# Ordering of the Vector engine's rotary scratch between the query and key passes of the retention layer

A Trainium2 kernel in raw Bass, reviewed for correctness before it was run.

## The reference

~~~python
import math
import jax, jax.numpy as jnp
from jax import lax
import numpy as np
D_MODEL = 1024
BATCH = 1
SEQ = 512
DEPTH = 2
N_MIXERS = 2
N_MLA_LAYERS = (DEPTH + 1) // 2
N_DIFF_LAYERS = DEPTH // 2
MLA_NOPE = 128
MLA_ROPE = 64
MLA_V = 128
MLA_HEADS = D_MODEL // MLA_V
MLA_Q_LORA = 384
MLA_KV_LORA = 256
MLA_ROPE_THETA = 10000.0
DIFF_HEAD_DIM = 64
DIFF_HEADS = D_MODEL // (2 * DIFF_HEAD_DIM)
DIFF_ROT_DIM = DIFF_HEAD_DIM // 4
ROPE_THETA = 500000.0
D_FF = 4 * D_MODEL
Q_BLOCK = 128
DEEPNORM_ALPHA = (2 * DEPTH) ** 0.25
DEEPNORM_BETA = (8 * DEPTH) ** -0.25
LN_EPS = 1e-5
RMS_EPS = 1e-6
def _layernorm(x, g, b):
    xf = x.astype(jnp.float32)
    mu = jnp.mean(xf, axis=-1, keepdims=True)
    var = jnp.mean(jnp.square(xf - mu), axis=-1, keepdims=True)
    y = (xf - mu) * lax.rsqrt(var + LN_EPS) * g.astype(jnp.float32) + b.astype(jnp.float32)
    return y.astype(x.dtype)
def _rmsnorm(x, g):
    xf = x.astype(jnp.float32)
    y = xf * lax.rsqrt(jnp.mean(jnp.square(xf), axis=-1, keepdims=True) + RMS_EPS)
    return (y * g.astype(jnp.float32)).astype(x.dtype)
def _rope(x, positions, theta):
    d = x.shape[-1]
    inv_freq = theta ** (-jnp.arange(0, d, 2, dtype=jnp.float32) / d)
    ang = positions.astype(jnp.float32)[:, :, None] * inv_freq
    cos = jnp.cos(ang)[:, :, None, :]
    sin = jnp.sin(ang)[:, :, None, :]
    xf = x.astype(jnp.float32)
    x1, x2 = xf[..., : d // 2], xf[..., d // 2:]
    out = jnp.concatenate([x1 * cos - x2 * sin, x2 * cos + x1 * sin], axis=-1)
    return out.astype(x.dtype)
def _partial_rope(x, positions, rot_dim, theta):
    return jnp.concatenate([_rope(x[..., :rot_dim], positions, theta), x[..., rot_dim:]], axis=-1)
def _to_blocks(t):
    b, s = t.shape[0], t.shape[1]
    return t.reshape(b, s // Q_BLOCK, Q_BLOCK, *t.shape[2:]).swapaxes(0, 1)
def _from_blocks(t):
    n, b, qb = t.shape[0], t.shape[1], t.shape[2]
    return t.swapaxes(0, 1).reshape(b, n * qb, *t.shape[3:])
def _causal_probs(q_blk, k, q_start, scale):
    s = jnp.einsum('bqhd,bkhd->bhqk', q_blk, k).astype(jnp.float32) * scale
    q_idx = q_start + jnp.arange(q_blk.shape[1])
    k_idx = jnp.arange(k.shape[1])
    s = jnp.where(k_idx[None, :] <= q_idx[:, None], s, -jnp.inf)
    return jax.nn.softmax(s, axis=-1)
def _mla(x, positions, w_dq, q_norm, w_uq, w_dkv, kv_norm, w_ukv, w_o):
    b, s, _ = x.shape
    h = MLA_HEADS
    cq = _rmsnorm(x @ w_dq, q_norm)
    q = (cq @ w_uq).reshape(b, s, h, MLA_NOPE + MLA_ROPE)
    q = jnp.concatenate([q[..., :MLA_NOPE], _rope(q[..., MLA_NOPE:], positions, MLA_ROPE_THETA)], axis=-1)
    ckv = x @ w_dkv
    c_kv = _rmsnorm(ckv[..., :MLA_KV_LORA], kv_norm)
    k_pe = _rope(ckv[..., None, MLA_KV_LORA:], positions, MLA_ROPE_THETA)
    kv = (c_kv @ w_ukv).reshape(b, s, h, MLA_NOPE + MLA_V)
    k = jnp.concatenate([kv[..., :MLA_NOPE], jnp.broadcast_to(k_pe, (b, s, h, MLA_ROPE))], axis=-1)
    v = kv[..., MLA_NOPE:]
    scale = (MLA_NOPE + MLA_ROPE) ** -0.5
    starts = jnp.arange(s // Q_BLOCK) * Q_BLOCK
    def block(args):
        q_blk, start = args
        p = _causal_probs(q_blk, k, start, scale)
        return jnp.einsum('bhqk,bkhd->bqhd', p.astype(v.dtype), v)
    o = _from_blocks(lax.map(block, (_to_blocks(q), starts)))
    return o.reshape(b, s, h * MLA_V) @ w_o
def _diff_attn(x, positions, w_qkv, lq1, lk1, lq2, lk2, subln, w_o, lambda_init):
    b, s, _ = x.shape
    h, dh = DIFF_HEADS, DIFF_HEAD_DIM
    q, k, v = jnp.split(x @ w_qkv, 3, axis=-1)
    q = _partial_rope(q.reshape(b, s, 2 * h, dh), positions, DIFF_ROT_DIM, ROPE_THETA).reshape(b, s, h, 2, dh)
    k = _partial_rope(k.reshape(b, s, 2 * h, dh), positions, DIFF_ROT_DIM, ROPE_THETA).reshape(b, s, h, 2, dh)
    v = v.reshape(b, s, h, 2 * dh)
    k1, k2 = k[..., 0, :], k[..., 1, :]
    lam = (jnp.exp(jnp.sum(lq1.astype(jnp.float32) * lk1.astype(jnp.float32)))
           - jnp.exp(jnp.sum(lq2.astype(jnp.float32) * lk2.astype(jnp.float32)))
           + lambda_init)
    scale = dh ** -0.5
    starts = jnp.arange(s // Q_BLOCK) * Q_BLOCK
    def block(args):
        q_blk, start = args
        p1 = _causal_probs(q_blk[..., 0, :], k1, start, scale)
        p2 = _causal_probs(q_blk[..., 1, :], k2, start, scale)
        a = p1 - lam * p2
        return jnp.einsum('bhqk,bkhd->bqhd', a.astype(v.dtype), v)
    o = _from_blocks(lax.map(block, (_to_blocks(q), starts)))
    o = _rmsnorm(o, subln) * (1.0 - lambda_init)
    return o.reshape(b, s, h * 2 * dh) @ w_o
def _sqrelu_mlp(x, w_up, w_down):
    return jnp.square(jax.nn.relu(x @ w_up)) @ w_down
def first_inputs(seed: int = 0) -> dict:
    key = jax.random.key(seed)
    ks = jax.random.split(key, 24)
    f32 = jnp.float32
    nrm = lambda k, shape, scale: jax.random.normal(k, shape, f32) * scale
    na, nd, L = N_MLA_LAYERS, N_DIFF_LAYERS, DEPTH
    x = jax.random.normal(ks[0], (BATCH, SEQ, D_MODEL), f32)
    offsets = jax.random.randint(ks[1], (BATCH, 1), 0, 4096, dtype=jnp.int32)
    positions = (jnp.arange(SEQ, dtype=jnp.int32)[None, :] + offsets).astype(jnp.int32)
    return {
        "x": x,
        "positions": positions,
        "ln_mix_g": 1.0 + nrm(ks[2], (L, D_MODEL), 0.02),
        "ln_mix_b": nrm(ks[3], (L, D_MODEL), 0.02),
        "mla_w_dq": nrm(ks[4], (na, D_MODEL, MLA_Q_LORA), D_MODEL ** -0.5),
        "mla_q_norm": 1.0 + nrm(ks[5], (na, MLA_Q_LORA), 0.02),
        "mla_w_uq": nrm(ks[6], (na, MLA_Q_LORA, MLA_HEADS * (MLA_NOPE + MLA_ROPE)), MLA_Q_LORA ** -0.5),
        "mla_w_dkv": nrm(ks[7], (na, D_MODEL, MLA_KV_LORA + MLA_ROPE), D_MODEL ** -0.5),
        "mla_kv_norm": 1.0 + nrm(ks[8], (na, MLA_KV_LORA), 0.02),
        "mla_w_ukv": nrm(ks[9], (na, MLA_KV_LORA, MLA_HEADS * (MLA_NOPE + MLA_V)), MLA_KV_LORA ** -0.5),
        "mla_w_o": nrm(ks[10], (na, MLA_HEADS * MLA_V, D_MODEL), DEEPNORM_BETA * (MLA_HEADS * MLA_V) ** -0.5),
        "diff_w_qkv": nrm(ks[11], (nd, D_MODEL, 3 * DIFF_HEADS * 2 * DIFF_HEAD_DIM), D_MODEL ** -0.5),
        "diff_lambda_q1": nrm(ks[12], (nd, DIFF_HEAD_DIM), 0.1),
        "diff_lambda_k1": nrm(ks[13], (nd, DIFF_HEAD_DIM), 0.1),
        "diff_lambda_q2": nrm(ks[14], (nd, DIFF_HEAD_DIM), 0.1),
        "diff_lambda_k2": nrm(ks[15], (nd, DIFF_HEAD_DIM), 0.1),
        "diff_subln": 1.0 + nrm(ks[16], (nd, 2 * DIFF_HEAD_DIM), 0.02),
        "diff_w_o": nrm(ks[17], (nd, DIFF_HEADS * 2 * DIFF_HEAD_DIM, D_MODEL), DEEPNORM_BETA * D_MODEL ** -0.5),
        "ln_ffn_g": 1.0 + nrm(ks[18], (L, D_MODEL), 0.02),
        "ln_ffn_b": nrm(ks[19], (L, D_MODEL), 0.02),
        "ffn_w_up": nrm(ks[20], (L, D_MODEL, D_FF), D_MODEL ** -0.5),
        "ffn_w_down": nrm(ks[21], (L, D_FF, D_MODEL), DEEPNORM_BETA * D_FF ** -0.5),
    }
def first_block(x, positions, ln_mix_g, ln_mix_b, mla_w_dq, mla_q_norm, mla_w_uq, mla_w_dkv,
              mla_kv_norm, mla_w_ukv, mla_w_o, diff_w_qkv, diff_lambda_q1, diff_lambda_k1,
              diff_lambda_q2, diff_lambda_k2, diff_subln, diff_w_o, ln_ffn_g, ln_ffn_b,
              ffn_w_up, ffn_w_down):
    for i in range(DEPTH):
        j = i // N_MIXERS
        if i % N_MIXERS == 0:
            m = _mla(x, positions, mla_w_dq[j], mla_q_norm[j], mla_w_uq[j], mla_w_dkv[j],
                     mla_kv_norm[j], mla_w_ukv[j], mla_w_o[j])
        else:
            lambda_init = 0.8 - 0.6 * math.exp(-0.3 * i)
            m = _diff_attn(x, positions, diff_w_qkv[j], diff_lambda_q1[j], diff_lambda_k1[j],
                           diff_lambda_q2[j], diff_lambda_k2[j], diff_subln[j], diff_w_o[j],
                           lambda_init)
        x = _layernorm(DEEPNORM_ALPHA * x + m, ln_mix_g[i], ln_mix_b[i])
        x = _layernorm(DEEPNORM_ALPHA * x + _sqrelu_mlp(x, ffn_w_up[i], ffn_w_down[i]),
                       ln_ffn_g[i], ln_ffn_b[i])
    return x
CHUNK = 64
FOX_HEADS = 8
FOX_HEAD_DIM = D_MODEL // FOX_HEADS
RET_HEADS = 4
RET_QK_DIM = D_MODEL // RET_HEADS
RET_V_DIM = 2 * D_MODEL // RET_HEADS
D_FF_2 = -(-8 * D_MODEL // (3 * 256)) * 256
ROPE_BASE = 10000.0
EPS = 1e-6
N_FOX_LAYERS = (DEPTH + 1) // 2
N_RET_LAYERS = DEPTH // 2
def rmsnorm(x, g):
    xf = x.astype(jnp.float32)
    y = xf * lax.rsqrt(jnp.mean(xf * xf, axis=-1, keepdims=True) + EPS)
    return (y * g.astype(jnp.float32)).astype(x.dtype)
def forgetting_attention(h, w_in, b_f, w_out):
    B, S, _ = h.shape
    H, dh = FOX_HEADS, FOX_HEAD_DIM
    proj = h @ w_in
    q = proj[..., :D_MODEL].reshape(B, S, H, dh).transpose(0, 2, 1, 3)
    k = proj[..., D_MODEL:2 * D_MODEL].reshape(B, S, H, dh).transpose(0, 2, 1, 3)
    v = proj[..., 2 * D_MODEL:3 * D_MODEL].reshape(B, S, H, dh).transpose(0, 2, 1, 3)
    log_f = jax.nn.log_sigmoid((proj[..., 3 * D_MODEL:] + b_f).astype(jnp.float32))
    c = jnp.cumsum(log_f, axis=1).transpose(0, 2, 1)
    nb = S // Q_BLOCK
    qb = q.reshape(B, H, nb, Q_BLOCK, dh).transpose(2, 0, 1, 3, 4)
    cb = c.reshape(B, H, nb, Q_BLOCK).transpose(2, 0, 1, 3)
    pos = jnp.arange(S)
    qpos = pos.reshape(nb, Q_BLOCK)
    scale = dh ** -0.5
    def block(args):
        qi, ci, pi = args
        s = jnp.einsum('bhqd,bhkd->bhqk', qi, k).astype(jnp.float32) * scale
        s = s + (ci[..., :, None] - c[:, :, None, :])
        s = jnp.where(pi[:, None] >= pos[None, :], s, -jnp.inf)
        p = jax.nn.softmax(s, axis=-1).astype(v.dtype)
        return jnp.einsum('bhqk,bhkd->bhqd', p, v)
    o = lax.map(block, (qb, cb, qpos))
    o = o.transpose(1, 0, 3, 2, 4).reshape(B, S, H * dh)
    return o @ w_out
def rotate(t, cos, sin):
    half = t.shape[-1] // 2
    t1, t2 = t[..., :half], t[..., half:]
    return jnp.concatenate([t1 * cos - t2 * sin, t1 * sin + t2 * cos], axis=-1)
def retention(h, w_in, w_out):
    B, S, _ = h.shape
    H, dk, dv, C = RET_HEADS, RET_QK_DIM, RET_V_DIM, CHUNK
    N = S // C
    proj = h @ w_in
    q = proj[..., :D_MODEL].reshape(B, S, H, dk)
    k = proj[..., D_MODEL:2 * D_MODEL].reshape(B, S, H, dk)
    v = proj[..., 2 * D_MODEL:4 * D_MODEL].reshape(B, S, H, dv)
    g = proj[..., 4 * D_MODEL:]
    half = dk // 2
    inv = ROPE_BASE ** (-jnp.arange(half, dtype=jnp.float32) / half)
    ang = jnp.arange(S, dtype=jnp.float32)[:, None] * inv[None, :]
    cos, sin = jnp.cos(ang)[:, None, :], jnp.sin(ang)[:, None, :]
    q = rotate(q.astype(jnp.float32), cos, sin)
    k = rotate(k.astype(jnp.float32), cos, sin) * (dk ** -0.5)
    v = v.astype(jnp.float32)
    log_gamma = jnp.log(jnp.asarray(1.0 - 2.0 ** (-5.0 - np.arange(H)), dtype=jnp.float32))
    idx = jnp.arange(C, dtype=jnp.float32)
    d_intra = jnp.exp(log_gamma[:, None, None] * jnp.abs(idx[:, None] - idx[None, :]))
    q_decay = jnp.exp(log_gamma[:, None] * (idx[None, :] + 1.0))
    k_decay = jnp.exp(log_gamma[:, None] * (C - 1.0 - idx[None, :]))
    chunk_decay = jnp.exp(log_gamma * C)
    to_chunks = lambda t: t.reshape(B, N, C, H, t.shape[-1]).transpose(1, 0, 3, 2, 4)
    qc, kc, vc = to_chunks(q), to_chunks(k), to_chunks(v)
    def step(state, inp):
        qi, ki, vi = inp
        a = jnp.einsum('bhid,bhjd->bhij', qi, ki) * d_intra
        inner = jnp.einsum('bhij,bhjv->bhiv', a, vi)
        cross = jnp.einsum('bhid,bhdv->bhiv', qi, state) * q_decay[None, :, :, None]
        new_state = state * chunk_decay[None, :, None, None] + jnp.einsum(
            'bhjd,bhjv->bhdv', ki * k_decay[None, :, :, None], vi)
        return new_state, inner + cross
    state0 = jnp.zeros((B, H, dk, dv), jnp.float32)
    _, y = lax.scan(step, state0, (qc, kc, vc))
    y = y.transpose(1, 0, 3, 2, 4).reshape(B, S, H, dv)
    mu = jnp.mean(y, axis=-1, keepdims=True)
    var = jnp.mean(jnp.square(y - mu), axis=-1, keepdims=True)
    y = ((y - mu) * lax.rsqrt(var + EPS)).reshape(B, S, H * dv).astype(h.dtype)
    return (jax.nn.silu(g) * y) @ w_out
def swiglu(h, w_in, w_out):
    gu = h @ w_in
    return (jax.nn.silu(gu[..., :D_FF_2]) * gu[..., D_FF_2:]) @ w_out
def second_inputs(seed: int = 0) -> dict:
    key = jax.random.key(seed)
    ks = jax.random.split(key, 12)
    f32 = jnp.float32
    x = jax.random.normal(ks[0], (BATCH, SEQ, D_MODEL), f32)
    norm_mix = 1.0 + 0.02 * jax.random.normal(ks[1], (DEPTH, D_MODEL), f32)
    norm_ffn = 1.0 + 0.02 * jax.random.normal(ks[2], (DEPTH, D_MODEL), f32)
    fox_w_in = jax.random.normal(ks[3], (N_FOX_LAYERS, D_MODEL, 3 * D_MODEL + FOX_HEADS), f32) * D_MODEL ** -0.5
    fox_b_f = 3.0 + 0.5 * jax.random.normal(ks[4], (N_FOX_LAYERS, FOX_HEADS), f32)
    fox_w_out = jax.random.normal(ks[5], (N_FOX_LAYERS, D_MODEL, D_MODEL), f32) * D_MODEL ** -0.5
    ret_w_in = jax.random.normal(ks[6], (N_RET_LAYERS, D_MODEL, 6 * D_MODEL), f32) * D_MODEL ** -0.5
    ret_w_out = jax.random.normal(ks[7], (N_RET_LAYERS, 2 * D_MODEL, D_MODEL), f32) * (2 * D_MODEL) ** -0.5
    ffn_w_in = jax.random.normal(ks[8], (DEPTH, D_MODEL, 2 * D_FF_2), f32) * D_MODEL ** -0.5
    ffn_w_out = jax.random.normal(ks[9], (DEPTH, D_FF_2, D_MODEL), f32) * D_FF_2 ** -0.5
    final_norm = 1.0 + 0.02 * jax.random.normal(ks[10], (D_MODEL,), f32)
    return {"x": x, "norm_mix": norm_mix, "norm_ffn": norm_ffn,
            "fox_w_in": fox_w_in, "fox_b_f": fox_b_f, "fox_w_out": fox_w_out,
            "ret_w_in": ret_w_in, "ret_w_out": ret_w_out,
            "ffn_w_in": ffn_w_in, "ffn_w_out": ffn_w_out, "final_norm": final_norm}
def second_block(x, norm_mix, norm_ffn, fox_w_in, fox_b_f, fox_w_out, ret_w_in, ret_w_out,
              ffn_w_in, ffn_w_out, final_norm):
    for i in range(DEPTH):
        h = rmsnorm(x, norm_mix[i])
        j = i // N_MIXERS
        if i % N_MIXERS == 0:
            x = x + forgetting_attention(h, fox_w_in[j], fox_b_f[j], fox_w_out[j])
        else:
            x = x + retention(h, ret_w_in[j], ret_w_out[j])
        h = rmsnorm(x, norm_ffn[i])
        x = x + swiglu(h, ffn_w_in[i], ffn_w_out[i])
    return rmsnorm(x, final_norm)
def setup_inputs(seed=0):
    out = dict(first_inputs(seed))
    for name, value in second_inputs(seed + 1).items():
        if name != "x":
            out[name + "_2"] = value
    return out
def reference(
    x, positions, ln_mix_g, ln_mix_b, mla_w_dq, mla_q_norm, mla_w_uq, mla_w_dkv, mla_kv_norm,
    mla_w_ukv, mla_w_o, diff_w_qkv, diff_lambda_q1, diff_lambda_k1, diff_lambda_q2,
    diff_lambda_k2, diff_subln, diff_w_o, ln_ffn_g, ln_ffn_b, ffn_w_up, ffn_w_down, norm_mix_2,
    norm_ffn_2, fox_w_in_2, fox_b_f_2, fox_w_out_2, ret_w_in_2, ret_w_out_2, ffn_w_in_2,
    ffn_w_out_2, final_norm_2,
):
    x = first_block(
        x, positions, ln_mix_g, ln_mix_b, mla_w_dq, mla_q_norm, mla_w_uq, mla_w_dkv,
        mla_kv_norm, mla_w_ukv, mla_w_o, diff_w_qkv, diff_lambda_q1, diff_lambda_k1,
        diff_lambda_q2, diff_lambda_k2, diff_subln, diff_w_o, ln_ffn_g, ln_ffn_b, ffn_w_up,
        ffn_w_down,
    )
    return second_block(
        x, norm_mix_2, norm_ffn_2, fox_w_in_2, fox_b_f_2, fox_w_out_2, ret_w_in_2, ret_w_out_2,
        ffn_w_in_2, ffn_w_out_2, final_norm_2,
    )
_drawn_inputs = setup_inputs
def setup_inputs(seed=0):
    import zlib
    import numpy as np
    out = dict(_drawn_inputs(seed))
    spreads = {}
    factors = {'mla_q_norm': 8.0,
     'mla_kv_norm': 8.0,
     'diff_lambda_q2': 8.0,
     'diff_subln': 5.651,
     'final_norm_2': 23.687,
     'norm_ffn_2': 2.692,
     'norm_mix_2': 2.89}
    for name, (base, spread) in spreads.items():
        noise = np.random.default_rng([zlib.crc32(name.encode()), seed]).standard_normal(out[name].shape)
        drawn = base * np.exp(spread * noise) if base else spread * noise
        out[name] = __import__('jax').numpy.asarray(drawn.astype(out[name].dtype))
    for name, factor in factors.items():
        out[name] = (out[name] * factor).astype(out[name].dtype)
    return out
~~~

## The kernel before

This version failed with a data race:

~~~text
RaceCondition: Single-core race (core 0)
WRITE(work) without proper synchronization with prior op READ(work) which is DVE instruction #1538, but this WRITE is only synchronized with DVE instructions through #1537.
Prior Instruction I-13695 : DVE TensorTensor out=[dt.float32@work_set+512:[[11520, 128], [1, 512]]] in=[dt.float32@work_set+10496:[[11520, 128], [1, 512]], dt.float32@work_set+9984:[[11520, 128], [1, 512]]] op=AluOpType.add  update:S[ret_q_roped]++1
Current Instruction I-13699 : DVE TensorScalarPtr out=[dt.float32@work_set+10496:[[11520, 128], [1, 512]]] in=[dt.float32@bank2_set:[[512, 128], [1, 512]], 0.0625, dt.float32@tokbuf_set+3584:[[4096, 128], [1, 512]]] op0=AluOpType.mult reverse0=False op1=AluOpType.mult reverse1=False apply_transpose=False is_tensor_scalar_addr=False is_scalar_tensor_tensor=True is_tensor_tensor_scan=False negate_second_output=False  update:S[ret_k_in]++1
~~~

Parts that the change does not touch are left out, as marked.

~~~python
import math
from contextlib import ExitStack
import concourse.bass as bass
import numpy as np
from concourse import mybir
F32 = mybir.dt.float32
F32R = mybir.dt.float32r
I32 = mybir.dt.int32
ACT = mybir.ActivationFunctionType
ALU = mybir.AluOpType
AX = mybir.AxisListType.X
P = 128
T = 512
TT = T // P
D = 1024
KC = D // P
PAIRS = 4
NOPE, ROPE, MV = 128, 64, 128
QL, KVL = 384, 256
FF = 4096
G1 = FF // 256
FF2 = 2816
G2 = FF2 // 256
RH, RDK, RDV = 4, 256, 512
ALPHA = 4 ** 0.25
LN_EPS, RMS_EPS = 1e-5, 1e-6
LAMBDA_INIT = 0.8 - 0.6 * math.exp(-0.3)
MLA_SCALE = (NOPE + ROPE) ** -0.5
DIFF_SCALE = 64 ** -0.5
FOX_SCALE = 128 ** -0.5
RET_SCALE = RDK ** -0.5
SLOT = 3 * 384 + 2 * 512
MASKED = -1e30
TWO_PI = (6.28125, 0.0019340515136718750, 2 * math.pi - 6.28125 - 0.0019340515136718750)
ROUND = 12582912.0
ROWS = {}
for _name, _n in (("mla_q_norm", 3), ("mla_kv_norm", 2), ("diff_subln", 1)):
    ROWS[_name] = (sum(n for _, n in ROWS.values()), _n)
NROWS = sum(n for _, n in ROWS.values())
PLAIN_SCORES = [(q, [(q, 0, 0)]) for q in range(TT)]
DIFF_SCORES = [(1, [(0, 0, 384), (2, 0, 0)]), (4, [(0, 1, 384), (2, 1, 0)]), (2, [(1, 0, 0), (1, 1, 256)]),
               (0, [(3, 0, 0)]), (3, [(3, 1, 0)])]
TURN_AT = {0: (0, 0), 1: (1, 0), 3: (1, 384), 2: (2, 0)}
TURNED = {kb: 512 * b + c for kb, (b, c) in TURN_AT.items()}
PACKED = {q: P * (q * (q + 1) // 2) for q in range(TT)}
# ... lines 46 to 56 left out
LAST_BANKS = (4, 5, 6, 7, 0, 1, 2, 3)
# ... lines 58 to 123 left out
UNITS, BLOCKS = plan()
NU = len(UNITS)
INDEX = {name: n for n, (name, _) in enumerate(UNITS)}
BLOCK = {b: n + 1 for n, b in enumerate(BLOCKS)}
UNIT_DONE = {}
# ... lines 129 to 134 left out
HEADS = 2 * PAIRS
ONCE_PER_HEAD = {"q_in": HEADS, "k_in": HEADS, "o_hi": HEADS, "o_lo": HEADS, "row_rec": TT * HEADS, "values": HEADS,
                 "turned": 3 * HEADS, "turned_in": 3 * HEADS, "probs": TT * HEADS, "v_in": TT * PAIRS, "acc": KC * PAIRS}
SHARED = [
# ... lines 139 to 148 left out
COUNTED = {f"{stage}_{event}": (f"{kind}_{event}", total * n)
# ... lines 150 to 164 left out
def memory(nc, ctx, dram):
    def sb(name, shape, dt=F32):
        return ctx.enter_context(nc.sbuf_tensor(name, shape, dt))
    m = Memory(nc, dram)
    sems = {}
    def sem(name):
        name = COUNTED.get(name, (name, 0))[0]
        if name not in sems:
            sems[name] = ctx.enter_context(nc.semaphore(name))
# ... lines 174 to 177 left out
    m.bank = [ctx.enter_context(nc.psum_tensor(f"bank{n}", [P, 512], F32)) for n in range(8)]
# ... lines 179 to 524 left out
def pe_pairs(m, pe, t, before_q=None):
# ... lines 526 to 530 left out
    def step(i, ps, project, attend):
# ... lines 532 to 550 left out
        if first and t == "mla":
            q_bank, k_bank, v_bank, rotated_bank = (u0, b[4]), (u1, o_bank), (b[2], b[3]), b[1]
        elif first:
            k_bank, v_bank = (u1, b[3]), (o_bank, u1)
        def queries(j):
            if first:
                pass
            elif j == 1:
                left("q_in", 2, 1)
            elif ps[0] == 1:
                left_before("v_in", TT, TT)
            elif ps[0] > 1:
                output_added(5)
            if t == "mla":
# ... lines 565 to 571 left out
        def keys(j):
            if first:
                pass
            elif j == 1:
                left("k_in", 2, 1)
            elif ps[0] == 1:
                left_before("v_in", TT, TT)
            elif ps[0] > 1:
                output_added(6)
            if t == "mla":
# ... lines 582 to 592 left out
        def values(tile):
            if tile == 0 and t != "mla":
                pe_weights(m, pe, unit("v"), i)
            if tile == 0 and not first:
                left("pe_in", 1, 1) if t == "mla" else left("q_in", 2, 2)
            elif tile == 2 and not (first and t == "mla"):
                left("k_in", 2, 1 if first else 2)
            out = v_bank[tile // 2][:, 256 * (tile % 2):256 * (tile % 2) + 256]
# ... lines 601 to 634 left out
        def attention(j):
            c = per_head(j)
            pe_turn(m, pe, t, c)
            if j == 1:
                pe.wait_ge(*m.upto("diff_o_taken" if t == "diff" else f"{t}_o_lo", c(1, 0)))
            elif ps[0] > 1:
                output_added(7)
            else:
# ... lines 643 to 666 left out
        if first and t != "mla":
            before_q()
            keys(0), gates[0]()
        elif project:
            queries(0), keys(0)
        if attend:
# ... lines 673 to 798 left out
def pe_retention(m, pe):
    s, b, mm, nc = m.sem, m.bank, m.nc.tensor.matmul, m.nc
    h = (m.h_hi, m.h_lo)
    def step(i, hs, project, attend):
# ... lines 803 to 807 left out
        def features(x, j):
# ... lines 809 to 811 left out
            if x == "k" and not first:
                left("q_in", 2, j + 1)
            elif not first:
                left_before("g_in", 2 * TT, 2 * TT)
            bank = b[2 + j] if first and x == "k" else b[j]
            pe_features(m, bank[:, :], weight(m, names, 2048, KC), j * P, h, KC)
        def tokens(x, half):
            names = [f"ret.{x}{half}{n}" for n in hs]
            pe_weights(m, pe, names, i)
            for t in range(TT):
                if x == "v" and half == 0:
                    if t < 2:
                        left("q_in" if first else "k_in", 2, t + 1)
                    elif hs[0] > 1:
                        pe.wait_ge(*m.upto("ret_acc", along(i, [KC * (n - 2) + KC for n in hs])))
                else:
# ... lines 828 to 859 left out
        def output():
            left_before("o_lo", 4, 4)
            for half in range(2):
                names = [f"ret.o{half}{n - 1}" for n in hs]
                pe_weights(m, pe, names, i)
                for n in range(4):
                    if half and project:
                        left_before("acc", KC, n + 1)
                    elif n >= 2 and project:
                        left("g_in", 2 * TT, TT + n + 1)
                    bank = b[4 + n] if project else b[LAST_BANKS[4 * half + n]]
# ... lines 871 to 991 left out
def act_pairs(m, act, t):
    s, b, run = m.sem, m.bank, m.nc.scalar.activation
    u0, u1, o_bank = b[5], b[6], b[7]
    def step(i, ps, project, attend):
# ... lines 996 to 1061 left out
        if project:
# ... lines 1063 to 1068 left out
            if t == "mla" and attend:
                split([f"mla.p{p + 1}" if p < PAIRS - 1 else f"mla.o{p}" for p in ps])
            elif attend:
                last = [f"{t}.o{p - 1}" for p in ps]
                split(after(last, 1))
# ... lines 1074 to 1222 left out
ROPE_STEPS = 8
# ... lines 1224 to 1296 left out
def dve_add_block(m, dve, t, n, bank, names, part, i, steps, first, sums=False):
# ... lines 1298 to 1302 left out
    if sums:
        v.scalar_tensor_tensor(out=x, in0=x, scalar=1.0, in1=bank[:, :], op0=ALU.mult, op1=ALU.add,
                               accum_out=m.x_sum[:, n:n + 1]).then_inc(s(f"{t}_acc"), 1)
    elif first and t in POST_NORMED:
        v.scalar_tensor_tensor(out=x, in0=x, scalar=ALPHA, in1=bank[:, :], op0=ALU.mult, op1=ALU.add).then_inc(s(f"{t}_acc"), 1)
    else:
# ... lines 1309 to 1360 left out
POST_NORMED = ("mla", "ffn0", "diff", "ffn1")
def dve_pairs(m, dve, t, end):
    s, b, v = m.sem, m.bank, m.nc.vector
    u0, u1, o_bank = b[5], b[6], b[7]
    def step(i, ps, project, attend):
# ... lines 1366 to 1408 left out
        def take(x, j):
# ... lines 1410 to 1412 left out
            if ps[0] == 0 and t == "mla" and j == 1:
                bank = b[{"q": 4, "k": 7}[x]]
            elif ps[0] == 0 and t != "mla":
                bank = b[{"q": (0, 1), "k": (6, 3)}[x][j]]
            if t == "diff":
# ... lines 1418 to 1421 left out
                    dve.wait_ge(*m.upto(f"diff_{x}_in", along(i, n)))
                steps = f"diff_{x}_steps"
                v.scalar_tensor_tensor(out=turned, in0=bank[:, :], scalar=scale, in1=m.rope_cos[:, :],
                                       op0=ALU.mult, op1=ALU.mult).then_inc(s(steps), 1)
                v.stream_shuffle(swapped, bank[:, :], ROT_SWAP).then_inc(s(steps), 1)
                dve.wait_ge(*m.upto(steps, along(i, [3 * a + 2 for a in n])))
                v.scalar_tensor_tensor(out=swapped, in0=swapped, scalar=scale, in1=m.rope_sin[:, :], op0=ALU.mult, op1=ALU.mult).then_inc(s(steps), 1)
                dve.wait_ge(*m.upto(steps, along(i, [3 * a + 3 for a in n])))
                v.tensor_tensor(out[:, j, :], turned, swapped, ALU.add).then_inc(s(f"diff_{x}_in"), 1)
                return
            if t == "fox":
                v.tensor_scalar(out[:, j, :], bank[:, :], FOX_SCALE if x == "q" else 1.0, None, ALU.mult).then_inc(s(f"fox_{x}_in"), 1)
                return
            rows = m.rb_q if x == "q" else m.rb[:, :]
            scale = 1.0 if x == "k" else MLA_SCALE
            v.scalar_tensor_tensor(out=out[:, j, :], in0=bank[:, :], scalar=scale, in1=rows, op0=ALU.mult, op1=ALU.mult)\
                .then_inc(s(f"{t}_{x}_in"), 1)
        def take_rotated():
            dve.wait_ge(*m.upto("blocks_done", block_done(i, unit("q"), "pe")))
            if ps[0]:
                dve.wait_ge(*m.upto("mla_pe_in", along(i, ps)))
            src = u0 if ps[0] else b[1]
            v.scalar_tensor_tensor(out=m.tmp[:, 2, :], in0=src[:, :], scalar=MLA_SCALE, in1=m.rb_q, op0=ALU.mult, op1=ALU.mult)\
                .then_inc(s("mla_pe_scaled"), 1)
            dve.wait_ge(*m.upto("mla_pe_scaled", along(i, [p + 1 for p in ps])))
            dve_rotate(m, dve, m.q_pe, m.tmp[:, 2, :], m.tmp[:, 0, :], m.tmp[:, 1, :], "mla_pe_steps",
                       lambda n: along(i, [6 * p + n for p in ps])).then_inc(s("mla_pe_in"), 1)
        def head_low(j):
            dve.wait_ge(*m.upto(f"{t}_o_hi", per_head(j)(1, 1)))
            src = m.tmp[:, 2, :] if t == "diff" else o_bank[:, :]
            v.tensor_tensor(m.act_lo[:, 5 + j, :], src, m.act_hi[:, 5 + j, :].bitcast(F32), ALU.subtract).then_inc(s(f"{t}_o_lo"), 1)
        def head_rstd(j):
            if t == "diff" and attend:
                dve.wait_ge(*m.upto("diff_sub_std", per_head(j)(1, 1)))
                dve_rstd(m, dve, "diff_sub", per_head(j)(1, 1))
        def head_norm(j):
            dve.wait_ge(*m.upto("diff_sub_spread", per_head(j)(1, 1)))
            dve.wait_ge(*m.upto("diff_o_raw", per_head(j)(1, 1)))
            v.scalar_tensor_tensor(out=m.tmp[:, 2, :], in0=m.tmp[:, 0, :], scalar=m.lam[:, 6:7], in1=o_bank[:, :],
                                   op0=ALU.mult, op1=ALU.mult).then_inc(s("diff_o_taken"), 1)
            head_low(j)
        if t == "fox" and ps[0] == 0:
            dve_fox_gates(m, dve, take)
        if t == "mla" and ps[0] == 0:
            dve.wait_ge(*m.upto("lat_rows", 2))
        if project and ps[0] == 0 and t == "diff":
            take("q", 0), take("q", 1), take("k", 0)
        elif project and not (t == "fox" and ps[0] == 0):
            take("q", 0), take("k", 0)
        if t == "mla" and not attend:
            take_rotated()
        if attend:
            if t != "diff":
                head_low(0)
            maxima(1), normalize(1)
        head_rstd(0)
        if project and not (t != "mla" and ps[0] == 0):
            take("q", 1)
            if t != "diff":
                take("k", 1)
        if project and attend and t == "mla":
            take_rotated()
        if attend:
            if t == "diff":
                head_norm(0)
            if t != "diff":
                head_low(1)
        if project and t == "diff":
            take("k", 1)
        head_rstd(1)
        if attend and t == "diff":
            head_norm(1)
        if t == "fox" and ps[0] == 0:
            dve.wait_ge(*m.upto("fox_neg_c", 8))
        if project:
            maxima(0, back=0)
        if project and not attend:
            normalize(0, back=0)
        if attend:
            banks = output_banks(t) if project else LAST_BANKS
            def add(n):
                dve_add_block(m, dve, t, n, b[banks[n % len(banks)]], [f"{t}.o{p - 1}" for p in ps], n, i, [p - 1 for p in ps], ps[0] == 1,
                              not project and t in POST_NORMED)
            if project:
                for n in range(KC):
                    add(n)
                    if 1 <= n <= TT:
                        normalize(0, 0, [n - 1])
            else:
                end(add, KC * (PAIRS - 1))
    step(None, [0], True, False)
    step(None, [1], True, True)
    with dve.Fori(0, PAIRS - 2) as i:
        step(i, list(range(2, PAIRS)), True, True)
    step(None, [PAIRS], False, True)
ROT_SWAP = list(range(8, 16)) + list(range(8)) + list(range(16, 32))
def dve_fox_gates(m, dve, take):
    s, b, v = m.sem, m.bank, m.nc.vector
    take("q", 0), take("q", 1), take("k", 0)
    dve.wait_ge(*m.upto("fox_logits", 1))
    for t in range(TT):
        v.tensor_tensor(m.gate_f[:, 0, t, :], b[2][:, 8 * t:8 * t + 8], m.b_f[:, :], ALU.add).then_inc(s("fox_z"), 1)
    z, e, log_f, ln, u, rec = (m.gate_f[:, n, :, :] for n in range(6))
    dve.wait_ge(*m.upto("fox_gate_steps", 2))
    v.tensor_scalar(u, e, 1.0, None, ALU.add).then_inc(s("fox_log1p"), 1)
    dve.wait_ge(*m.upto("fox_log1p", 1))
    v.scalar_tensor_tensor(out=e, in0=u, scalar=-1.0, in1=e, op0=ALU.add, op1=ALU.subtract).then_inc(s("fox_log1p"), 1)
    v.reciprocal(rec, u).then_inc(s("fox_log1p"), 1)
    dve.wait_ge(*m.upto("fox_log1p", 3))
    v.tensor_tensor(e, e, rec, ALU.mult).then_inc(s("fox_log1p"), 1)
    dve.wait_ge(*m.upto("fox_gate_steps", 3))
    v.scalar_tensor_tensor(out=log_f, in0=z, scalar=0.0, in1=ln, op0=ALU.min, op1=ALU.subtract).then_inc(s("fox_log1p"), 1)
    dve.wait_ge(*m.upto("fox_log1p", 5))
    v.tensor_tensor(log_f, log_f, e, ALU.add).then_inc(s("fox_log_f"), 1)
    dve.wait_ge(*m.upto("fox_sums", 1))
    v.tensor_copy(m.c_cols[:, :, :].rearrange("p t h -> p (t h)"), b[4][:, 128:128 + 8 * TT]).then_inc(s("fox_c_cols"), 1)
    take("k", 1)
def dve_lambda(m, dve):
    s, v = m.sem, m.nc.vector
    dve.wait_ge(*m.upto("lam_in", 64))
    for n in range(2):
        v.tensor_tensor(m.lam_in[:, n, :] if n == 0 else m.lam_in[:, 2, :], m.lam_in[:, 2 * n, :], m.lam_in[:, 2 * n + 1, :], ALU.mult)\
            .then_inc(s("lam_products"), 1)
        dve.wait_ge(*m.upto("lam_products", n + 1))
        v.tensor_reduce(m.lam[:, n:n + 1], m.lam_in[:, 2 * n, :], AX, ALU.add).then_inc(s("lam_dots"), 1)
    v.tensor_scalar(m.lam[:, 6:7], col(m, "diff_subln", 0), 1.0 - LAMBDA_INIT, None, ALU.mult).then_inc(s("lam_steps"), 1)
    dve.wait_ge(*m.upto("lam_exp", 1))
    v.tensor_tensor(m.lam[:, 4:5], m.lam[:, 2:3], m.lam[:, 3:4], ALU.subtract).then_inc(s("lam_steps"), 1)
    dve.wait_ge(*m.upto("lam_steps", 2))
    v.tensor_scalar(m.lam[:, 5:6], m.lam[:, 4:5], LAMBDA_INIT, -1.0, ALU.add, ALU.mult).then_inc(s("lam_steps"), 1)
    dve.wait_ge(*m.upto("lam_steps", 3))
def dve_relu_mlp(m, dve, t, norm, end):
    s, b, v = m.sem, m.bank, m.nc.vector
    def up(gs, i=None):
        for j in range(2):
            dve.wait_ge(*m.upto(f"{t}_relu", along(i, [2 * g + j + 1 for g in gs])))
            v.tensor_tensor(m.square[:, j, :], m.relu[:, j, :], m.relu[:, j, :], ALU.mult).then_inc(s(f"{t}_squared"), 1)
            dve.wait_ge(*m.upto(f"{t}_squared", along(i, [2 * g + j + 1 for g in gs])))
            dve.wait_ge(*m.upto(f"{t}_a_hi", along(i, [2 * g + j + 1 for g in gs])))
            at = 2 * (gs[0] % 2) + j
            v.tensor_tensor(m.act_lo[:, at, :], m.square[:, j, :], m.act_hi[:, at, :].bitcast(F32), ALU.subtract).then_inc(s(f"{t}_a_lo"), 1)
    def adder(gs, i=None):
        def add(n):
            last = gs[0] == G1 - 1
            dve_add_block(m, dve, t, n, b[LAST_BANKS[n] if last else 4 + n % 4], [f"{t}.d{g}" for g in gs], n, i, gs, gs[0] == 0, last)
        return add
    def down(gs, i=None):
        for n in range(KC):
            adder(gs, i)(n)
    up([0])
    if t == "ffn0":
        dve_rope(m, dve, "diff", 2)
    up([1])
    dve.wait_ge(*m.upto(f"{norm}_done", TT))
    down([0])
    with dve.Fori(0, (G1 - 2) // 2) as i:
        for e in range(2):
            up(range(2 + e, G1, 2), i)
            down(range(1 + e, G1 - 1, 2), i)
    end(adder([G1 - 1]), KC * (G1 - 1))
def dve_swiglu(m, dve, t, end):
    s, b, v = m.sem, m.bank, m.nc.vector
    def up(gs, i=None):
        at = 2 * (gs[0] % 2)
        for j in range(2):
            dve.wait_ge(*m.upto("blocks_done", block_done(i, [f"{t}.u{g}" for g in gs], j)))
            dve.wait_ge(*m.upto(f"{t}_silu", along(i, [2 * g + j + 1 for g in gs])))
            if gs[0]:
                dve.wait_ge(*m.upto(f"{t}_a_hi", along(i, [2 * g + j - 1 for g in gs])))
            v.tensor_tensor(m.prod[:, j, :], b[2 + j][:, :], m.silu[:, j, :], ALU.mult).then_inc(s(f"{t}_prod"), 1)
            dve.wait_ge(*m.upto(f"{t}_prod", along(i, [2 * g + j + 1 for g in gs])))
            dve.wait_ge(*m.upto(f"{t}_a_hi", along(i, [2 * g + j + 1 for g in gs])))
            v.tensor_tensor(m.act_lo[:, at + j, :], m.prod[:, j, :], m.act_hi[:, at + j, :].bitcast(F32), ALU.subtract)\
                .then_inc(s(f"{t}_a_lo"), 1)
    def adder(gs, i=None):
        def add(n):
            bank = b[LAST_BANKS[n] if gs[0] == G2 - 1 else 4 + n % 4]
            dve_add_block(m, dve, t, n, bank, [f"{t}.d{g}" for g in gs], n, i, gs, gs[0] == 0)
        return add
    def down(gs, i=None):
        for n in range(KC):
            adder(gs, i)(n)
    up([0]), up([1]), down([0])
    with dve.Fori(0, (G2 - 3) // 2) as i:
        for e in range(2):
            gs = range(2 + e, G2 - 1, 2)
            up(gs, i), down(range(1 + e, G2 - 2, 2), i)
    up([G2 - 1]), down([G2 - 2])
    end(adder([G2 - 1]))
def dve_retention(m, dve, end):
    s, b, v = m.sem, m.bank, m.nc.vector
    def step(i, hs, project, attend):
        def left_before(sem, per, more):
            dve.wait_ge(*m.upto(f"ret_{sem}", along(i, [per * (x - 1) + more for x in hs])))
        def take(x):
            out, scale = (m.q, 1.0) if x == "q" else (m.k, RET_SCALE)
            t = [m.rtmp[:, n, :] for n in range(4)]
            steps = s(f"ret_{x}_steps")
            def before(n):
                dve.wait_ge(steps, along(i, [3 * h + n for h in hs]))
            for j in range(2):
                dve.wait_ge(*m.upto("blocks_done", block_done(i, [f"ret.{x}{h}" for h in hs], j)))
                bank = b[2 + j] if hs[0] == 0 and x == "k" else b[j]
                v.scalar_tensor_tensor(out=t[j], in0=bank[:, :], scalar=scale, in1=m.ret_cos, op0=ALU.mult, op1=ALU.mult).then_inc(steps, 1)
                v.scalar_tensor_tensor(out=t[2 + j], in0=bank[:, :], scalar=scale, in1=m.ret_sin, op0=ALU.mult, op1=ALU.mult)\
                    .then_inc(s(f"ret_{x}_in"), 1)
            dve.wait_ge(*m.upto(f"ret_{x}_in", along(i, [2 * h + 2 for h in hs])))
            before(2)
            v.tensor_tensor(out[:, 0, :], t[0], t[3], ALU.subtract).then_inc(steps, 1)
            v.tensor_tensor(out[:, 1, :], t[2], t[1], ALU.add).then_inc(s(f"ret_{x}_roped"), 1)
            before(3)
        if attend:
            head = along(i, [h - 1 for h in hs]) if hs[0] > 1 else hs[0] - 1
            for n, kb in enumerate((0, 1, 3, 2)):
                bank, at = TURN_AT[kb]
                w = T - kb * P
                left_before("scores", TT, (1, 3, 3, 4)[n])
                decay = m.decay[:, bass.ds(head, 1), 0:w] if i is not None else m.decay[:, head, 0:w]
                v.tensor_tensor(m.ra[:, TURNED[kb]:TURNED[kb] + w], b[2 + bank][:, at:at + w], decay, ALU.mult).then_inc(s("ret_decayed"), 1)
        if project:
            if hs[0] == 0:
                dve.wait_ge(*m.upto("ret_tables_in", 32))
            take("q")
        if attend:
            for q in range(TT):
                left_before("values", TT, q + 1)
                v.bn_stats(m.y_stats[:, q, :], b[2 + q][:, :]).then_inc(s("ret_y_stats"), 1)
            left_before("y_stats", TT, TT)
            v.memset(m.y_shift[:, :], 0.0).then_inc(s("ret_y_cleared"), 1)
            for q in range(TT):
                v.bn_aggr(m.y_mean[:, q, :], m.y_stats[:, q, :]).then_inc(s("ret_y_mean"), 1)
            left_before("y_std", 1, 1)
            v.reciprocal(m.y_rstd[:, :], m.y_std[:, :]).then_inc(s("ret_y_rstd"), 1)
            left_before("y_rstd", 1, 1)
            v.scalar_tensor_tensor(out=m.y_shift[:, :], in0=m.y_mean[:, :, 0], scalar=-1.0, in1=m.y_rstd[:, :], op0=ALU.mult, op1=ALU.mult)\
                .then_inc(s("ret_y_shift"), 1)
            left_before("g_in", 2 * TT, 2 * TT)
            for q in range(TT):
                left_before("y_normed", TT, q + 1)
                v.tensor_tensor(m.ry[:, q, :], m.ry[:, q, :], m.rg[:, q, :], ALU.mult).then_inc(s("ret_gated"), 1)
        if project:
            take("k")
        if attend:
            for c in range(4):
                left_before("o_hi", 4, c + 1)
                v.tensor_tensor(m.act_lo[:, c, :], b[2 + c][:, :], m.act_hi[:, c, :].bitcast(F32), ALU.subtract).then_inc(s("ret_o_lo"), 1)
            def add(n):
                bank = b[4 + n % 4] if project else b[LAST_BANKS[n]]
                dve_add_block(m, dve, "ret", n, bank, [f"ret.o{n // 4}{h - 1}" for h in hs], n % 4, i, [h - 1 for h in hs], hs[0] == 1)
            if project:
                for n in range(KC):
                    add(n)
            else:
                for n in range(TT):
                    add(n)
                end(lambda tile: add(TT + tile))
    step(None, [0], True, False)
    step(None, [1], True, True)
    with dve.Fori(0, RH - 2) as i:
        step(i, list(range(2, RH)), True, True)
    step(None, [RH], False, True)
def dve_end(m, dve, add):
    def scale(tile):
        dve_rms_tile(m, dve, "out", tile, m.x[:, tile, :], 5)
    add(0), add(1), scale(0), add(2), scale(1), add(3), scale(2), scale(3)
def dve_program(m, dve):
    dve_start(m, dve)
    def layernorm(n, t, to):
        return lambda add, count: dve_layernorm(m, dve, add, f"{t}_acc", count, f"ln{n}", n + 1, to)
    def whole_tile(add):
        def both(tile):
            add(2 * tile), add(2 * tile + 1)
        return both
    dve_pairs(m, dve, "mla", layernorm(0, "mla", "ffn0"))
    dve_relu_mlp(m, dve, "ffn0", "ln0", layernorm(1, "ffn0", "diff"))
    dve_lambda(m, dve)
    dve.wait_ge(*m.upto("diff_rope_made", 2))
    dve.wait_ge(*m.upto("ln1_done", TT))
    dve_pairs(m, dve, "diff", layernorm(2, "diff", "ffn1"))
    dve_relu_mlp(m, dve, "ffn1", "ln2", layernorm(3, "ffn1", "fox"))
    dve.wait_ge(*m.upto("fox_wf_hi", 1))
    m.nc.vector.tensor_tensor(m.wf_lo[:, :, :], m.wf[:, :, :], m.wf_hi[:, :, :].bitcast(F32), ALU.subtract).then_inc(m.sem("fox_wf_lo"), 1)
    dve_pairs(m, dve, "fox", lambda add, count: dve_rms(m, dve, whole_tile(add), "sw0", 2))
    dve_swiglu(m, dve, "sw0", lambda add: dve_rms(m, dve, whole_tile(add), "ret", 3))
    dve_retention(m, dve, lambda add: dve_rms(m, dve, add, "sw1", 4))
    dve_swiglu(m, dve, "sw1", lambda add: dve_end(m, dve, whole_tile(add)))
def two_blocks(nc, dram):
    with ExitStack() as ctx:
        m = memory(nc, ctx, dram)
        block = ctx.enter_context(nc.Block())
        @block.sync
        def _(sp):
            sp_program(m, sp)
        @block.gpsimd
        def _(pool):
            pool_program(m, pool)
        @block.scalar
        def _(act):
            act_program(m, act)
        @block.tensor
        def _(pe):
            pe_program(m, pe)
        @block.vector
        def _(dve):
            dve_program(m, dve)
def constants():
    at = np.arange(P)
    c = {"c_square": np.zeros((P, 3 * P + 4), np.float32)}
    c["c_square"][:, 0:P] = np.eye(P)
    c["c_square"][:, P:2 * P] = np.where(at[None, :] > at[:, None], MASKED, 0.0)
    c["c_square"][:, 2 * P:3 * P] = at[:, None] <= at[None, :]
    mla = 10000.0 ** (-np.arange(0, ROPE, 2) / ROPE)
    rot = 500000.0 ** (-np.arange(0, 16, 2) / 16)
    c["c_square"][:, 3 * P] = mla[at % 32]
    c["c_square"][:, 3 * P + 1] = np.where(at % 64 < 32, -1.0, 1.0)
    c["c_square"][:, 3 * P + 2] = np.where(at % 64 < 16, rot[at % 8], 0.0)
    c["c_square"][:, 3 * P + 3] = np.where(at % 64 < 8, -1.0, 1.0)
    c["c_sel"] = np.repeat(np.eye(8, dtype=np.float32)[:, :, None], P, axis=2)
    key, query = at[:, None], np.arange(T)[None, :]
    decay = [np.where(key // 64 <= query // 64, (1.0 - 2.0 ** (-5.0 - h)) ** np.abs(query - key), 0.0) for h in range(RH)]
    inv = (10000.0 ** (-np.arange(P) / P)).astype(np.float32)
    ang = np.arange(T, dtype=np.float32)[None, :] * inv[:, None]
    c["c_decay"] = np.concatenate(decay, axis=1).astype(np.float32)
    c["c_angles"] = np.concatenate([np.cos(ang), np.sin(ang)], axis=1).astype(np.float32)
    return c
_INS = ["x", "positions", "ln_mix_g", "ln_mix_b", "mla_w_dq", "mla_q_norm", "mla_w_uq", "mla_w_dkv", "mla_kv_norm", "mla_w_ukv",
        "mla_w_o", "diff_w_qkv", "diff_lambda_q1", "diff_lambda_k1", "diff_lambda_q2", "diff_lambda_k2", "diff_subln", "diff_w_o",
        "ln_ffn_g", "ln_ffn_b", "ffn_w_up", "ffn_w_down", "norm_mix_2", "norm_ffn_2", "fox_w_in_2", "fox_b_f_2", "fox_w_out_2",
        "ret_w_in_2", "ret_w_out_2", "ffn_w_in_2", "ffn_w_out_2", "final_norm_2"]
def kernel(**inputs):
    import concourse.bacc as bacc
    from concourse.bass_utils import run_bass_kernel_spmd
    nc = bacc.Bacc("TRN2", target_bir_lowering=False, num_devices=1)
    arrays, dram = {}, {}
    given = {name: np.ascontiguousarray(inputs[name]) for name in _INS}
    for name, a in {**given, **constants()}.items():
        arrays[f"in_{name}"] = a
        dram[name] = nc.dram_tensor(f"in_{name}", a.shape, mybir.dt.from_np(a.dtype), kind="ExternalInput").ap()
    dram["out"] = nc.dram_tensor("out_0", (1, T, D), F32, kind="ExternalOutput").ap()
    two_blocks(nc, dram)
    r = run_bass_kernel_spmd(nc, [arrays], core_ids=[0])
    return r.results[0]["out_0"]
~~~

## The change

Both passes of the retention rotary embedding, queries then keys for each head, use the same four scratch planes `m.rtmp`. The change makes each pass wait until the previous pass has finished its last read of that scratch. Keys wait for the same head's `ret_q_roped`; queries of every head after the first wait for the previous head's `ret_k_roped`. Arithmetic, banks and instruction order stay as they were.

~~~diff
--- before.py
+++ after.py
@@ -1618,8 +1618,12 @@
             t = [m.rtmp[:, n, :] for n in range(4)]
             steps = s(f"ret_{x}_steps")
             def before(n):
                 dve.wait_ge(steps, along(i, [3 * h + n for h in hs]))
+            if x == "k":
+                dve.wait_ge(*m.upto("ret_q_roped", along(i, [h + 1 for h in hs])))
+            elif hs[0]:
+                dve.wait_ge(*m.upto("ret_k_roped", along(i, hs)))
             for j in range(2):
                 dve.wait_ge(*m.upto("blocks_done", block_done(i, [f"ret.{x}{h}" for h in hs], j)))
                 bank = b[2 + j] if hs[0] == 0 and x == "k" else b[j]
                 v.scalar_tensor_tensor(out=t[j], in0=bank[:, :], scalar=scale, in1=m.ret_cos, op0=ALU.mult, op1=ALU.mult).then_inc(steps, 1)
~~~

## The check

The check is the build for the chip, then a run in the instruction-level simulator with its race detector on. The run must end, and the outputs must be finite and agree with the reference within bounds. The ways it can end:

A. it passes
B. a data race: two accesses to the same memory (SBUF, PSUM or DRAM) that nothing orders, a PSUM bank conflict among them
C. a semaphore race: a wait that different increments can meet, or an increment or clear that is not ordered with a wait and can change what the wait sees
D. deadlock or hang: instructions wait on each other for ever, whether the build finds the cycle, the simulator stops, or the run times out
E. NaN or inf turns up in an output or on the way
F. wrong values: finite, but they differ from the reference by more than the check allows
G. a read of memory that was never written or still holds another tile's data, or an access out of bounds
H. the build refuses the kernel: no space, an operand or instruction that the hardware rules do not allow, or a check of the builder such as low-precision accumulation
I. the chip stops the program with an error

## The review, before the run

**The reported race.** `take` writes planes in the order t0, t2, t1, t3. It then runs `out[:, 0, :] = t[0] - t[3]`, which increments `ret_x_steps`, and `out[:, 1, :] = t[2] + t[1]`, which increments `ret_x_roped`. The closing `before(3)` waits only for the subtract. The next pass may therefore overwrite t0 and t3, but nothing orders its writes of t2 and t1 after the add. The report matches: the add reads `work_set+10496` and `+9984`, and the key pass writes `+10496` while synchronized only through #1537.

**Does the new wait cover it?** For head 0's keys the wait is `ret_q_roped >= 1`, and the add is that semaphore's first increment. The detector states its knowledge as "through #n", so reaching the add covers the subtract as well. t1 and t2 are both closed, because the wait precedes the `j` loop.

**Counts over every trip.**
- `ret_q_roped` rises by one per head. The key waits are 1, 2, then 3 and 4 in the loop (`hs = [2, 3]`, `h + 1`).
- `ret_k_roped` rises by one per head. The query waits are none, 1, then 2 and 3, which is the number of earlier key passes.
- The last step has `project` false and calls no `take`.
- `along(i, hs)` has the same form as the existing `along(i, ps)`.

**Deadlock.** Each awaited increment belongs to a DVE instruction issued earlier in DVE program order. No new edge between engines appears.

**Semaphore race.** The report prints `S[ret_q_roped]` unmapped. In the code shown, the add in `take` is the only incrementer of each name. `m.upto` would add any base, so a shared name should still work.

**Other same-engine hazards in retention.**
- From head 1 on, query to key was already ordered by `left_before("y_stats", TT, TT)`, a DVE semaphore incremented after the query add. Key to next query should be ordered through the scores. Only head 0, with no attend work between its passes, was exposed.
- `m.q` and `m.k` are rewritten after the previous head's score waits, whose counts reach 4 of 4.
- `m.ra` is rewritten after the previous step waited for all four `values`.
- `y_stats`, `y_mean`, `y_rstd` and `y_shift` are reused after the `y_std`, `y_rstd` and `y_normed` waits. The second `y_shift` write is ordered after the memset by the `y_rstd` wait.
- `act_lo` is reused after the output blocks it fed; `dve_add_block` receives their names to wait on.

**PSUM.**
- Head 0's keys use b[2] and b[3], so they do not meet the queries in b[0] and b[1]. Later keys use b[j] behind `left("q_in", 2, j + 1)`. `q_in` is incremented by the second read of each bank.
- Decay reads b[3] only after count 3, so kb 1 and kb 3 are both written.
- Output reuses b[4] and b[5] after `o_lo`. With `project`, b[6] and b[7] wait for `g_in` TT+3 and TT+4, and the second half waits for `acc`.
- The final output goes to `LAST_BANKS` after `o_lo` 4, which in DVE order follows the earlier adds and the `g_in` wait.

**Shapes, uninitialised reads, numerics.** Waits change no operand, dtype, address or value. Planes are written before they are read, behind `ret_x_in` and `before(2)`.

**Least trust.** The failed run stopped at head 0's keys. It says nothing about the rest of retention, the second SwiGLU or the final norm. The ACT code for `v_in`, `g_in` and `y_normed`, and part of the PE code for tokens, scores and values, are not shown. A second missing edge there, such as rewriting `rg` or `ry` against `ret_gated`, would surface as another data race. A wrong value would have to predate this change.

Chances: A 0.63, B 0.17, C 0.03, D 0.04, E 0.01, F 0.07, G 0.02, H 0.02, I 0.01.

Forecast: A.

## The result

The version passed the check. It also gave the right result on a Trainium2 chip.

## Why

**The edge that was missing.** In `take`, the cosine and sine products fill `t[0]`, `t[2]`, `t[1]`, `t[3]` in that order. The subtract then reads `t[0]` and `t[3]` and raises `steps`. The add reads `t[2]` and `t[1]` and raises `ret_{x}_roped`.

`steps` rises three times per head: two cosine products and the subtract. The closing `before(3)` therefore ends at the subtract. The tool said the same: the add was #1538 and the reported write was synchronized only through #1537. That write, at `work_set+10496` with factor 0.0625, is the key pass's first sine product into `t[2]`.

**What orders it now.** Before its first write, the key pass runs `dve.wait_ge(*m.upto("ret_q_roped", along(i, [h + 1 for h in hs])))`. The add is the instruction that raises that semaphore, so the wait covers its reads of both `t[2]` and `t[1]`. The wait stands ahead of the `for j` loop, so no plane is rewritten earlier. The earlier run stopped at this place. This version ran to the end with the detector on and gave the right values.

**Counts.** Each head raises `ret_q_roped` once and `ret_k_roped` once.
- Keys of heads 0, 1, 2 and 3 wait for 1, 2, 3 and 4. At that point that many query adds have been issued.
- Queries of heads 1, 2 and 3 wait for 1, 2 and 3, the number of key adds already issued. `elif hs[0]:` skips head 0, which has no earlier key pass.
- The last step has `project` false and takes nothing.

Every awaited increment comes from an earlier instruction of the same Vector engine stream, so the waits cannot close a cycle.

**Slips that would have broken it (not run).**
- With `hs` in place of `[h + 1 for h in hs]` on the key side, head 0 would wait for 0 and the reported race would remain.
- With `h + 1` and no guard on the query side, head 0's queries would wait for a key add. That add comes later in the same engine's program, so the engine would never reach it.
- Changing the closing `before(3)` to `before(4)` would also stall: the fourth increment of head 0's `steps` does not exist, and the next head's comes later in the same stream.
- With the wait placed after the `for j` loop, the overwrite would already have been issued.

**The rest of the layer.** Head 0 is the bare case: `step(None, [0], True, False)` runs the two passes with nothing between them. From head 1 on, attention work lies between query and key passes, including `left_before("y_stats", TT, TT)`. That wait is on instructions issued after the query add.

Between a key pass and the next query pass stand the `left_before("scores", ...)` waits. They probably order the key add too, since the scores need the finished keys.

**Not settled.** The one run without the query-side wait stopped at head 0's keys, before any query pass that this wait guards, so whether it is needed is open. The failing run reported one race and says nothing of later code. The pass shows that, in this run, no other race was reported in the rest of the program.

## On a chip

A simulator pass alone leaves timing-dependent behaviour open; the Trainium skill's "VectorE: DVE Perf Modes" measures stale same-engine reads after a write when no semaphore stands between, but it does not measure the write-after-read order at issue here. This version also gave the right result on a Trainium2 chip; whether the earlier version would have gone wrong there is not run.

## The review in hindsight

The forecast was right. The step that decided it was matching the report to the code: "The closing `before(3)` waits only for the subtract", followed by the finding that the add is the increment the new wait asks for. The counts per head and the observation that each increment is earlier in Vector engine order closed the deadlock question.

One step is looser than its conclusion. The review says "Key to next query should be ordered through the scores" and then "Only head 0 ... was exposed". The second sentence treats the first as proved. The new query-side wait makes the point harmless to the forecast, because it orders that pair whether or not the scores do.

The 0.17 kept for another race was reasonable: the earlier run had stopped at head 0's keys and could not vouch for anything after them.

## What to carry to other kernels

When scratch is reused by a second pass on the same engine, find the last reader of each plane and check that the waits of the next pass reach that very instruction. A wait on an earlier reader's semaphore leaves the planes of a later reader uncovered, as `before(3)` did here. Check an added wait with real counts for the first trip, for the trips inside a loop and for the last step, and confirm that each awaited increment comes earlier in the waiting engine's own order when that engine also makes it.
